# A change to a kernel

A Trainium2 kernel in raw Bass. Each change is traced through the code before it is run; then its result is given, and at the end why.

## The inputs

From the reference program:

~~~python
D_MODEL = 1024
BATCH = 1
SEQ = 1024
DEPTH = 1
DEC_BATCH = 8
DEC_SEQ = 1
PAST_LEN = 1024
PAGE_SIZE = 128
NSA_HEADS = 8
NSA_KV_HEADS = 2
NSA_GROUP = NSA_HEADS // NSA_KV_HEADS
HEAD_DIM = 64
CMP_BLOCK = 32
SEL_BLOCK = 64
TOP_N = 16
WINDOW = 512
N_KV_SLOTS = 4
QBLK = 64
SCALE = HEAD_DIM ** -0.5
NSA_WIDTH = NSA_HEADS * HEAD_DIM
KV_WIDTH = NSA_KV_HEADS * HEAD_DIM
HG_HEADS = 4
HG_DIM = 128
HG_WIDTH = HG_HEADS * HG_DIM
HG_CHUNK = 64
HG_SCALE = HG_DIM ** -0.5
REL_BUCKETS = 32
REL_MAX_DIST = 128
D_FF = 2816
CONV_W = 3
EPS = 1e-6
SPLITS = (NSA_WIDTH, 6 * KV_WIDTH, 3 * NSA_HEADS, HG_WIDTH, HG_WIDTH, HG_WIDTH, HG_WIDTH, 2 * D_MODEL)
SPLIT_IDX = tuple(int(v) for v in np.cumsum(SPLITS)[:-1])
C_IN = sum(SPLITS)
kernel_name = 'nsa_hgrn2_convffn_hybrid_step'
~~~

The reference program's inputs, by name, type and shape:

~~~text
x_prompt: float32 [1, 1024, 1024]
x_sample: float32 [8, 1, 1024]
cache_kv: float32 [1, 80, 128, 4, 2, 64]
page_table: int32 [8, 8]
state_kv_win: float32 [1, 8, 512, 2, 2, 64]
state_hgrn: float32 [1, 8, 4, 128, 128]
state_conv: float32 [1, 8, 2, 2816]
rel_table: float32 [32, 8]
hg_lb_logits: float32 [2, 512]
norm1_g: float32 [1, 1024]
w_in: float32 [1, 1024, 5400]
q_norm_g: float32 [1, 64]
k_norm_g: float32 [1, 3, 64]
phi_k_w1: float32 [1, 32, 64, 64]
phi_k_w2: float32 [1, 64, 64]
phi_v_w1: float32 [1, 32, 64, 64]
phi_v_w2: float32 [1, 64, 64]
hg_norm_g: float32 [1, 128]
w_nsa_out: float32 [1, 512, 1024]
w_hg_out: float32 [1, 512, 1024]
w_o: float32 [1, 1024, 1024]
norm2_g: float32 [1, 1024]
w_gate: float32 [1, 1024, 2816]
w_up: float32 [1, 1024, 2816]
conv_w: float32 [1, 3, 2816]
conv_b: float32 [1, 2816]
w_down: float32 [1, 2816, 1024]
~~~

## The kernel

This version passes the check below. Parts that the changes do not touch are left out, as marked.

~~~python
import concourse.bass as bass
from concourse import mybir
F32 = mybir.dt.float32
FR = mybir.dt.float32r
I32 = mybir.dt.int32
ALU = mybir.AluOpType
ACT = mybir.ActivationFunctionType
AX = mybir.AxisListType.X
P = 128
D = 1024
KD = D // P
SEQ = 1024
NS = 8
NT = SEQ + NS
TC = NT // 3
NTT = 9
HEADS, GROUPS, HD = 8, 2, 64
R = HEADS // GROUPS
HG = 512
FF = 2816
KF = FF // P
# ... lines 22 to 25 left out
def rows(tt):
    return P if tt < 8 else NS
class Core:
    def __init__(self, nc):
        self.nc = nc
        self.base = 16512
        self.top = self.base + 212800
        self.psum = nc.alloc_psum_tensor("psum", [P, 8, 512], F32)
        self.n = 0
        self.open = []
        self.turns = nc.alloc_semaphore("sp_turns")
    def low(self, name, shape, dt=F32):
        size = 4
        for s in shape[1:]:
            size *= s
        size = (size + 31) // 32 * 32
        assert self.base + size <= self.top, (name, self.base + size - self.top)
        t = self.nc.alloc_sbuf_tensor_at(name, list(shape), dt, offset=self.base)
        self.base += size
        return t
# ... lines 46 to 52 left out
        return self.nc.alloc_sbuf_tensor_at(name, list(shape), dt, offset=self.top)
    def sem(self, name):
        self.n += 1
        s = self.nc.alloc_semaphore(f"{name}_{self.n}")
        self.open.append(s)
        return s
# ... lines 59 to 62 left out
def load_and_norm(c, io, tables, early):
# ... lines 64 to 75 left out
    sq, mv, iv, rt, scaled, raw_t, norm_t, raw_a, raw_v, hi, lo = (
# ... lines 77 to 81 left out
    with nc.Block() as block:
        @block.sync
        def _(sp):
            def load(tt):
                n = rows(tt)
                if tt >= 3:
                    sp.wait_ge(raw_t, 2 * (tt - 2))
                    sp.wait_ge(scaled, tt - 2)
                at = io["x_prompt"][0, tt * P:tt * P + n, :] if tt < 8 else io["x_sample"][:, 0, :]
                sp.dma_start(xs[0:n, tt % 3, :], at).then_inc(x_in[tt % 3], 16)
            for tt in range(NTT):
                load(tt)
            early(sp)
        @block.gpsimd
        def _(pool):
            tables.pool(pool)
            for tt in range(NTT):
                n = rows(tt)
                pool.wait_ge(raw_a, tt + 1)
                pool.wait_ge(raw_v, tt + 1)
                pool.dma_start(x_v[:, :, tt * P:tt * P + n], xt[:, tt % 3, :, 0:n]).then_inc(c.spill[tt % 3], 16)
# ... lines 103 to 165 left out
        def _(pe):
# ... lines 167 to 195 left out
            pe.wait_ge(raw_a, NTT)
            pe.wait_ge(raw_v, NTT)
            pe.wait_ge(lo, 2 * NTT)
            pe.transpose(c.psum[:, 4, 0:113], ctr[0:113, :], c.ident[0:113, 0:113]).then_inc(ct_t, 1)
    c.base = low0
def three_pass(pe, out, parts, first=True, last=True):
    n = len(parts)
    for k, (wh, wl, xh, xl) in enumerate(parts):
        pe.matmul(out, wh, xh, start=(first and k == 0), stop=False)
        pe.matmul(out, wh, xl, start=False, stop=False)
        mm = pe.matmul(out, wl, xh, start=False, stop=(last and k == n - 1))
    return mm
def wait_turn(c, sp, sem, value):
    sp.wait_ge(sem, value)
    sp.sem_inc(c.turns, 1)
FF_GROUPS = (6, 6, 6, 4)
def finish(c, io, x_at, o_at):
# ... lines 213 to 216 left out
    at_ = lambda name, shape, dt, offset: nc.alloc_sbuf_tensor_at(name, list(shape), dt, offset=offset)
    raw = c.low("t_raw", [P, 2, KD, P])
    wh = c.low("t_wh", [P, 2, KD, P], FR)
    wl = c.low("t_wl", [P, 2, KD, P], FR)
    m_at = c.base
    mh = c.low("mh", [P, KD, NT], FR)
    ml = c.low("ml", [P, KD, NT], FR)
    st = c.low("conv_state", [P, KF, 2 * NS])
    tail = c.low("gate_tail", [P, KF, 2 + NS])
    t_at = c.base
# ... lines 227 to 229 left out
    c.base = t_at
# ... lines 231 to 233 left out
    c.base = low0
    row = 4 * NT
    gate = at_("gate", [P, 2 + NT], F32, t_at)
    rs = at_("rs2", [P, NT], F32, t_at + 2 * row)
    x2 = c.x2 = at_("x2b", [P, KD, NT], F32, x_at)
    gh = at_("xgh", [P, KD, NT], FR, x_at + KD * row)
    gl = at_("xgl", [P, KD, NT], FR, o_at)
    hh = at_("hh", [P, 6, NT], FR, m_at)
# ... lines 242 to 247 stand in the diff
    r_in = [c.sem(f"tr_in{i}") for i in range(2)]
    hi, raw_free = c.sem("t_hi"), c.sem("t_raw_free")
    pair, sig, m_free, merged, m_hi, m_lo = (c.sem("m_" + x) for x in ("pair", "sig", "free", "merged", "hi", "lo"))
    g_hi, g_lo, squared, summed, ssum, ms, inv, root = (
        c.sem("g_" + x) for x in ("hi", "lo", "squared", "summed", "ssum", "ms", "inv", "root"))
    cv, act_done, act_scaled, hid_done, hh_done, h_ready, h_free, tail_d = (
# ... lines 254 to 259 stand in the diff
    hg_v = io["w_hg_out"][0].rearrange("(k p) n -> p k n", p=P)
    o_v = io["w_o"][0].rearrange("(k p) n -> p k n", p=P)
    x_v = c.xt_dram.rearrange("p (k t) -> p k t", k=KD)
    g_v = io["w_gate"][0].rearrange("(k p) n -> p k n", p=P)
    u_v = io["w_up"][0].rearrange("(k p) n -> p k n", p=P)
    d_v = io["w_down"][0].rearrange("(k p) n -> p k n", p=P)
    W0, W1, W2, CB = 16, 38, 60, 82
    starts = [sum(FF_GROUPS[:g]) for g in range(len(FF_GROUPS))]
# ... lines 268 to 275 stand in the diff
            rows16 = io["state_conv"][0].rearrange("s j n -> (s j) n")
            for u in range(NM):
                ch, g = divmod(u, 2)
                at = C_MG + g * D + ch * P
                if u >= 2:
                    sp.wait_ge(raw_free, u + 1)
                sp.dma_start(raw[:, g, :, :], w_v[:, :, at:at + P]).then_inc(w_in[g], 16)
                if u == 0:
# ... lines 284 to 286 left out
                if g == 0:
                    for x in range(GROUPS):
                        sp.dma_start(wy[x * HD:(x + 1) * HD, 0, :, :], n_v[x][:, :, ch * P:(ch + 1) * P]).then_inc(y_in[0], 16)
                else:
                    sp.dma_start(wy[:, 1, :, :], hg_v[:, :, ch * P:(ch + 1) * P]).then_inc(y_in[1], 16)
# ... lines 292 to 295 left out
                if u == 12:
                    sp.dma_start(io["conv_sample"][0, :, 0, :], io["state_conv"][0, :, 1, :]).then_inc(win, 16)
            def residual(w):
                if w < 2:
                    sp.wait_ge(m_lo, 3 * KD)
                else:
                    sp.wait_ge(bank_free[w % 2], w // 2 + 1)
                sp.dma_start(res[:, w % 2, :], x_v[:, w, :]).then_inc(r_in[w % 2], 16)
            for w in range(NO):
                u = U0 + w
                sp.wait_ge(raw_free, u + 1)
                sp.dma_start(raw[:, w % 2, :, :], o_v[:, :, w * P:(w + 1) * P]).then_inc(w_in[w % 2], 16)
                if w >= 1:
                    residual(w - 1)
            residual(NO - 1)
            def load(u, b, src, at, nk):
                at = sp.snap(at)
                turn = sp.snap(u + 1)
                wait_turn(c, sp, raw_free, turn)
                sp.dma_start(raw[:, b, 0:nk, :], src[:, :, bass.ds(at, P)]).then_inc(w_in[b], 16)
            for g, n in enumerate(FF_GROUPS):
# ... lines 317 to 326 stand in the diff
            act.preload_act_table(ACT.Sigmoid)
            def high(u):
                b = u % 2
                act.wait_ge(w_in[b], 16 * (u // 2 + 1))
                if u >= U0 + 2:
                    act.wait_ge(prod[b], u // 2 - BASE + 1)
                elif u >= 2:
                    act.wait_ge(pair, 3 * (u - 2) + 3)
                act.activation(wh[:, b, :, :], raw[:, b, :, :], ACT.Copy).then_inc(hi, 1)
            def merged_high(ch):
                for t in range(3):
                    n = 3 * ch + t
                    act.wait_ge(merged, n + 1)
                    act.activation(mh[:, ch, cols(t)], gm[:, 3 * (ch % 2) + t, :], ACT.Copy).then_inc(m_hi, 1)
# ... lines 341 to 352 left out
            act.preload_act_table(ACT.Sqrt)
            for w in range(NO):
                high(U0 + w + 1)
                act.wait_ge(bank_free[w % 2], w // 2 + 2)
                if w == 0:
                    act.activation(acc[:, :], x2[:, 0, :], ACT.Square).then_inc(squared, 1)
                else:
                    if w >= 2:
                        act.wait_ge(summed, w - 1)
                    act.activation(sq[:, :], x2[:, w, :], ACT.Square).then_inc(squared, 1)
                act.activation(gh[:, w, :], x2[:, w, :], ACT.Copy, scale=c.ct[:, 8 + w:9 + w]).then_inc(g_hi, 1)
            def high_in_loop(u, b, half):
                act.wait_ge(w_in[b], half * 16 + 16)
                act.wait_ge(prod[b], half + (1 - BASE))
                act.activation(wh[:, b, :, :], raw[:, b, :, :], ACT.Copy).then_inc(hi, 1)
            def tile(g, i, first):
                h0 = units[g] // 2
                t0 = starts[g]
                high_in_loop(i * 2 + (units[g] + 1), 1, i + h0)
                if first:
                    high_in_loop(units[g] + 2, 0, h0 + 1)
                    act.wait_ge(inv, 1)
                    act.activation(rs[:, :], acc[:, :], ACT.Sqrt).then_inc(root, 1)
                    act.preload_act_table(ACT.Silu)
                act.wait_ge(bank_free[0], i + (h0 + (2 - BASE)))
                act.activation(tail[:, bass.ds(i + t0, 1), :].rearrange("p a t -> p (a t)"), gate[:, SEQ:2 + NT],
                               ACT.Copy).then_inc(tail_d, 1)
                if not first:
                    high_in_loop(i * 2 + (units[g] + 2), 0, i + (h0 + 1))
                act.wait_ge(cv, i * 6 + (6 * t0 + 12))
                act.activation(act_c[:, :], act_c[:, :], ACT.Silu).then_inc(act_done, 1)
                act.wait_ge(hid_done, i + (t0 + 1))
                act.activation(hh[:, bass.ds(i, 1), :].rearrange("p a t -> p (a t)"), hid[:, :], ACT.Copy).then_inc(hh_done, 1)
            for g, n in enumerate(FF_GROUPS):
                if g == 0:
                    tile(0, 0, True)
                with act.Fori(1 if g == 0 else 0, n) as i:
                    tile(g, i, False)
                h1 = units[g] // 2 + n
                def down_turn(i, last):
                    high_in_loop(i * 2 + (units[g] + 2 * n + 1), 1, i + h1)
                    if not last:
                        high_in_loop(i * 2 + (units[g] + 2 * n + 2), 0, i + (h1 + 1))
# ... lines 396 to 405 stand in the diff
            dve.sem_inc(bank_free[0], 1)
            dve.sem_inc(bank_free[1], 1)
            dve.sem_inc(cv, 6)
            dve.wait_ge(st_t, 1)
            dve.tensor_copy(st[:, :, :].rearrange("p k r -> p (k r)"), c.psum[:, 7, 0:KF * 16]).then_inc(st_s, 1)
            def low(u, b):
                dve.wait_ge(hi, u + 1)
                dve.tensor_tensor(wl[:, b, :, :], raw[:, b, :, :], wh[:, b, :, :].bitcast(F32), ALU.subtract).then_inc(raw_free, 1)
            def merged_low(ch):
                for t in range(3):
                    n = 3 * ch + t
                    dve.wait_ge(m_hi, n + 1)
                    dve.tensor_tensor(ml[:, ch, cols(t)], gm[:, 3 * (ch % 2) + t, :], mh[:, ch, cols(t)].bitcast(F32),
                                      ALU.subtract).then_inc(m_lo, 1)
            low(0, 0)
            for u in range(NM):
                ch, g = divmod(u, 2)
                low(u + 1, 1 - g)
                for t in range(3):
                    n = 3 * u + t
                    y = c.psum[:, 2 * (n % 4) + 1, 0:TC]
                    mine = gm[:, 3 * (ch % 2) + t, :]
                    dve.wait_ge(sig, n + 1)
                    if g == 0:
                        if ch >= 2:
                            dve.wait_ge(m_lo, 3 * (ch - 2) + t + 1)
                        dve.tensor_tensor(mine, sg[:, n % 4, :], y, ALU.mult).then_inc(m_free, 1)
                        if t == 0 and ch:
                            merged_low(ch - 1)
                    else:
                        dve.tensor_tensor(sg[:, n % 4, :], sg[:, n % 4, :], y, ALU.mult).then_inc(m_free, 1)
                        dve.wait_ge(m_free, n + 1)
                        dve.tensor_tensor(mine, mine, sg[:, n % 4, :], ALU.add).then_inc(merged, 1)
            merged_low(KD - 1)
            for w in range(NO):
                b = w % 2
                low(U0 + w + 1, 1 - b)
                dve.wait_ge(prod[b], w // 2 + 2)
                dve.wait_ge(r_in[b], 16 * (w // 2 + 1))
                dve.tensor_tensor(three(x2[:, w, :]), c.psum[:, 3 * b:3 * b + 3, 0:TC], three(res[:, b, :]), ALU.add).then_inc(bank_free[b], 1)
                if w:
                    dve.wait_ge(squared, w + 1)
                    if w >= 2:
                        dve.wait_ge(summed, w - 1)
                    dve.tensor_tensor(acc[:, :], acc[:, :], sq[:, :], ALU.add).then_inc(summed, 1)
                dve.wait_ge(g_hi, w + 1)
                dve.scalar_tensor_tensor(out=gl[:, w, :], in0=x2[:, w, :], scalar=c.ct[:, 8 + w:9 + w],
                                         in1=gh[:, w, :].bitcast(F32), op0=ALU.mult, op1=ALU.subtract).then_inc(g_lo, 1)
            def scale():
                for t in range(3):
                    dve.wait_ge(ssum, t + 1)
                    dve.tensor_scalar(rs[:, cols(t)], c.psum[:, 6 + t % 2, 0:TC], 1.0 / D, EPS, ALU.mult, ALU.add).then_inc(ms, 1)
                dve.wait_ge(ms, 3)
                dve.reciprocal(acc[:, :], rs[:, :]).then_inc(inv, 1)
            def tile(g, i, first):
                h0 = units[g] // 2
                t0 = starts[g]
                low(i * 2 + (units[g] + 1), 1)
                if first:
                    scale()
                    low(units[g] + 2, 0)
                    dve.memset(gate[:, 0:2], 0.0)
                    dve.wait_ge(root, 1)
                dve.wait_ge(prod[0], i + (h0 + (2 - BASE)))
                dve.wait_ge(cv, i * 6 + (6 * t0 + 6))
                if not first:
                    dve.wait_ge(tail_d, i + t0)
                dve.tensor_tensor(three(gate[:, 2:2 + NT]), c.psum[:, 0:3, 0:TC], three(rs[:, :]), ALU.mult).then_inc(bank_free[0], 1)
                if not first:
                    low(i * 2 + (units[g] + 2), 0)
                dve.wait_ge(bank_free[0], i + (h0 + (2 - BASE)))
                col = lambda base: c.ct[:, bass.ds(i + (t0 + base), 1)]
                srow = st[:, bass.ds(i + t0, 1), :].rearrange("p a (s j) -> p (a j) s", j=2)
                n0 = 6 * t0 + 6
                dve.tensor_scalar(act_c[:, 0:SEQ], gate[:, 0:SEQ], col(W0), col(CB), ALU.mult, ALU.add).then_inc(cv, 1)
                dve.tensor_scalar(act_c[:, SEQ:NT], srow[:, 0, :], col(W0), col(CB), ALU.mult, ALU.add).then_inc(cv, 1)
                dve.wait_ge(cv, i * 6 + (n0 + 1))
                dve.scalar_tensor_tensor(out=act_c[:, 0:SEQ], in0=gate[:, 1:SEQ + 1], scalar=col(W1), in1=act_c[:, 0:SEQ],
                                         op0=ALU.mult, op1=ALU.add).then_inc(cv, 1)
                dve.wait_ge(cv, i * 6 + (n0 + 2))
                dve.scalar_tensor_tensor(out=act_c[:, SEQ:NT], in0=srow[:, 1, :], scalar=col(W1), in1=act_c[:, SEQ:NT],
                                         op0=ALU.mult, op1=ALU.add).then_inc(cv, 1)
                dve.wait_ge(cv, i * 6 + (n0 + 3))
                dve.scalar_tensor_tensor(out=act_c[:, 0:SEQ], in0=gate[:, 2:SEQ + 2], scalar=col(W2), in1=act_c[:, 0:SEQ],
                                         op0=ALU.mult, op1=ALU.add).then_inc(cv, 1)
                dve.wait_ge(cv, i * 6 + (n0 + 4))
                dve.scalar_tensor_tensor(out=act_c[:, SEQ:NT], in0=gate[:, SEQ + 2:NT + 2], scalar=col(W2), in1=act_c[:, SEQ:NT],
                                         op0=ALU.mult, op1=ALU.add).then_inc(cv, 1)
# ... lines 494 to 496 left out
                dve.wait_ge(prod[1], i + (h0 + (2 - BASE)))
                dve.tensor_tensor(three(hid[:, :]), three(act_c[:, :]), c.psum[:, 3:6, 0:TC], ALU.mult).then_inc(hid_done, 1)
                dve.wait_ge(hid_done, i + (t0 + 1))
                dve.sem_inc(bank_free[1], 1)
                dve.wait_ge(hh_done, i + (t0 + 1))
                dve.tensor_tensor(hl[:, bass.ds(i, 1), :].rearrange("p a t -> p (a t)"), hid[:, :],
                                  hh[:, bass.ds(i, 1), :].rearrange("p a t -> p (a t)").bitcast(F32), ALU.subtract).then_inc(h_ready, 1)
            for g, n in enumerate(FF_GROUPS):
                if g:
                    dve.wait_ge(h_free, g)
                if g == 0:
                    tile(0, 0, True)
                with dve.Fori(1 if g == 0 else 0, n) as i:
                    tile(g, i, False)
                h1 = units[g] // 2 + n
                def down_turn(i, last):
                    for b in range(2):
                        if not (last and b):
                            low(i * 2 + (units[g] + 2 * n + 1 + b), 1 - b)
                        dve.wait_ge(prod[b], i + (h1 + (2 - BASE)))
                        y = x2[:, bass.ds(i * 2 + b, 1), :].rearrange("p a (u t) -> p (a u) t", u=3)
                        dve.tensor_tensor(y, y, c.psum[:, 3 * b:3 * b + 3, 0:TC], ALU.add).then_inc(bank_free[b], 1)
# ... lines 519 to 528 stand in the diff
            pe.sem_inc(prod[1], 1)
            pe.wait_ge(st_in, 16)
            for k in range(KF):
                mm = pe.transpose(c.psum[:, 7, k * 16:(k + 1) * 16], state_rows[:, k * P:(k + 1) * P], c.ident[0:16, 0:16])
            mm.then_inc(st_t, 1)
            def weights(b):
                return lambda k: (wh[:, b, k, :], wl[:, b, k, :])
            for u in range(NM):
                ch, g = divmod(u, 2)
                pe.wait_ge(raw_free, u + 3)
                for t in range(3):
# ... lines 540 to 544 left out
                    three_pass(pe, c.psum[:, 2 * (n % 4), 0:TC],
                               [(wh[:, g, k, :], wl[:, g, k, :], c.xh[:, k, cols(t)], c.xl[:, k, cols(t)]) for k in range(KD)])
                    if t == 0:
                        pe.wait_ge(y_in[g], (32 if g == 0 else 16) * (ch + 1))
# ... lines 549 to 552 left out
            def by_channel(b, xh, xl, ready, each, between=None):
                for k in range(KD):
# ... lines 555 to 557 left out
                    for t in range(3):
                        mm = three_pass(pe, c.psum[:, 3 * b + t, 0:TC], [(wh[:, b, k, :], wl[:, b, k, :], xh[:, k, cols(t)], xl[:, k, cols(t)])],
                                        first=(k == 0), last=(k == KD - 1))
                mm.then_inc(prod[b], 1)
            def by_token(b, xh, xl):
                for t in range(3):
                    mm = three_pass(pe, c.psum[:, 3 * b + t, 0:TC],
                                    [(wh[:, b, k, :], wl[:, b, k, :], xh[:, k, cols(t)], xl[:, k, cols(t)]) for k in range(KD)])
                mm.then_inc(prod[b], 1)
            for w in range(NO):
                b = w % 2
                pe.wait_ge(raw_free, U0 + w + 3)
                pe.wait_ge(bank_free[b], w // 2 + 1)
# ... lines 571 to 582 left out
            def product(u, b, half, first=False):
                pe.wait_ge(raw_free, u + 3)
                pe.wait_ge(bank_free[b], half + (1 - BASE))
                if first:
# ... lines 587 to 589 left out
            def down(u, b, half, g, n):
                pe.wait_ge(raw_free, u + 3)
                pe.wait_ge(bank_free[b], half + (1 - BASE))
                for k in range(n):
                    pe.wait_ge(h_ready, starts[g] + k + 1)
                    for t in range(3):
                        mm = three_pass(pe, c.psum[:, 3 * b + t, 0:TC], [(wh[:, b, k, :], wl[:, b, k, :], hh[:, k, cols(t)], hl[:, k, cols(t)])],
                                        first=(k == 0), last=(k == n - 1))
                mm.then_inc(prod[b], 1)
            for g, n in enumerate(FF_GROUPS):
                h0 = units[g] // 2
                if g == 0:
                    product(units[0], 0, h0, True)
                    product(units[0] + 1, 1, h0)
# ... lines 604 to 671 stand in the diff
        raw = c.low("raw" + tag, [P, 3, 512])
    wh = c.low("wh" + tag, [P, KD, 512], FR)
    wl = c.low("wl" + tag, [P, KD, 512], FR)
    first = 0 if w_in is None else 3
    if w_in is None:
        w_in = [c.sem(f"w_in{i}{tag}") for i in range(3)]
    hi, lo, used = c.sem("w_hi" + tag), c.sem("w_lo" + tag), c.sem("w_used" + tag)
    z_done, z_free = c.sem("z_done" + tag), c.sem("z_free" + tag)
    w_v = io["w_in"][0].rearrange("(k p) n -> p k n", p=P)
    steps = [(j, tt) for j in range(len(tiles)) for tt in range(NTT)]
    with nc.Block() as block:
        @block.sync
        def _(sp):
            for j, pieces in enumerate(tiles):
                for k in range(KD):
                    q = j * KD + k
                    if q < first:
                        continue
                    if q >= 3:
                        sp.wait_ge(lo, q - 2)
                    at = 0
                    for c0, w in pieces:
                        sp.dma_start(raw[:, q % 3, at:at + w], w_v[:, k, c0:c0 + w]).then_inc(w_in[q % 3], 16)
                        at += w
            if sp_end:
                sp_end(sp)
        @block.gpsimd
        def _(pool):
            for n, (j, tt) in enumerate(steps):
                pool_tile(pool, n, j, tt)
            pool_end(pool)
        counts = [0, 0, 0]
        arrived = {}
        for j, pieces in enumerate(tiles):
# ... lines 706 to 709 left out
        def _(act):
            def high(j):
                w = sum(x for _, x in tiles[j])
                for k in range(KD):
                    q = j * KD + k
                    act.wait_ge(w_in[q % 3], arrived[q])
                    if j:
                        act.wait_ge(used, (j - 1) * KD + k + 1)
                    act.activation(wh[:, k, 0:w], raw[:, q % 3, 0:w], ACT.Copy).then_inc(hi, 1)
            high(0)
            for n, (j, tt) in enumerate(steps):
                if tt == NTT - 1 and j + 1 < len(tiles):
                    high(j + 1)
                act.wait_ge(z_done, n + 1)
                act_tile(act, n, j, tt, c.psum[0:rows(tt), n % 3, :])
            act_end(act)
        @block.vector
        def _(dve):
            def low(j):
                w = sum(x for _, x in tiles[j])
                for k in range(KD):
                    q = j * KD + k
                    dve.wait_ge(hi, q + 1)
                    dve.tensor_tensor(wl[:, k, 0:w], raw[:, q % 3, 0:w], wh[:, k, 0:w].bitcast(F32), ALU.subtract).then_inc(lo, 1)
            low(0)
            for n, (j, tt) in enumerate(steps):
                if tt == NTT - 1 and j + 1 < len(tiles):
                    low(j + 1)
                dve_tile(dve, n, j, tt, c.psum[0:rows(tt), n % 3, :], z_free)
        @block.tensor
        def _(pe):
            for n, (j, tt) in enumerate(steps):
# ... lines 742 to 747 left out
                for k in range(KD):
                    if tt == 0:
                        pe.wait_ge(lo, j * KD + k + 1)
                    mm = three_pass(pe, out, [(c.xh[:, k, tok], c.xl[:, k, tok], wh[:, k, 0:w], wl[:, k, 0:w])],
                                    first=(k == 0), last=(k == KD - 1))
# ... lines 753 to 761 left out
def first_weights(c, io, spare):
    after, c.base = c.base, spare
    raw = c.low("raw_n", [P, 3, 512])
    c.base = after
    w_in = [c.sem(f"first_w{i}") for i in range(3)]
# ... lines 767 to 771 left out
def project_nsa(c, io, tables, spare, raw, w_in):
    after, c.base = c.base, spare
# ... lines 774 to 776 left out
    c.base = after
# ... lines 778 to 782 left out
    kept = c.sem("n_kept")
    c.kept = c.sem("x_kept")
# ... lines 785 to 821 left out
        j, tt = divmod(n, NTT)
# ... lines 823 to 875 left out
        j, tt = divmod(n, NTT)
# ... lines 877 to 889 left out
    def pool_tile(pool, n, j, tt):
# ... lines 891 to 900 left out
        if j == 1:
            pool.wait_ge(ready, n + 1)
            pool.wait_ge(cpy, n - NTT + 1)
            dst = (io["kv_prompt"][0, 0, tt * P:(tt + 1) * P] if tt < 8 else io["kv_sample"][0, :, 0]).rearrange("t a g d -> t (a g d)")
            pool.dma_start(dst, wk[0:m, n % 3, :]).then_inc(out[n % 3], 16)
        if j == 2 and tt >= 4:
            pool.wait_ge(ready, n + 1)
            dst = (io["win_prompt"][0, 0, (tt - 4) * P:(tt - 3) * P] if tt < 8 else io["win_sample"][0, :, 511]).rearrange("t a g d -> t (a g d)")
# ... lines 909 to 939 left out
def recurrent_mixer(c, io):
# ... lines 941 to 947 left out
    raw = c.low("r_raw", [P, 2, KD, P])
    wh = c.low("r_wh", [P, 2, KD, P], FR)
    wl = c.low("r_wl", [P, 2, KD, P], FR)
# ... lines 951 to 972 left out
    w_in = [c.sem(f"r_w_in{i}") for i in range(2)]
    v_in, m_in, so, es_out, ss_in = (c.sem("r_" + x) for x in ("v_in", "m_in", "so", "es_out", "ss_in"))
    lb_v, lb_e, zeroed = c.sem("r_lb_v"), c.sem("r_lb_e"), c.sem("r_zeroed")
    hi, lo, p_done, p_free, f_raw, f_done, q_done, k_done = (
# ... lines 977 to 997 left out
    with nc.Block() as block:
        @block.sync
        def _(sp):
            def load(u):
                kind, h = tiles[u]
                at0 = columns[kind] + h * P
                if u >= 2:
                    sp.wait_ge(lo, u - 1)
                sp.dma_start(raw[:, u % 2, :, :], w_v[:, :, at0:at0 + P]).then_inc(w_in[u % 2], 16)
# ... lines 1007 to 1031 left out
        def _(pe):
# ... lines 1033 to 1144 left out
            for hb in range(HB):
                n, half = divmod(hb, 2)
# ... lines 1147 to 1321 left out
            def low(u):
                dve.wait_ge(hi, u + 1)
                dve.tensor_tensor(wl[:, u % 2, :, :], raw[:, u % 2, :, :], wh[:, u % 2, :, :].bitcast(F32), ALU.subtract).then_inc(lo, 1)
# ... lines 1325 to 1438 left out
    c.base = low0
# ... lines 1440 to 1446 left out
def position_constants(np):
# ... lines 1448 to 1462 left out
    row, col = np.arange(P)[:, None], np.arange(P)[None, :]
# ... lines 1464 to 1474 left out
        self.c, self.io = c, io
# ... lines 1476 to 1479 left out
        self.S = {x: c.sem("pt_" + x) for x in ("small", "mm", "v", "w", "all", "wts")}
    def weights(self, pool):
        c, io = self.c, self.io
# ... lines 1483 to 1488 left out
        c, io, S = self.c, self.io, self.S
# ... lines 1490 to 1496 left out
        c, io, S = self.c, self.io, self.S
# ... lines 1498 to 1507 left out
        c, S = self.c, self.S
# ... lines 1509 to 1514 left out
        c, S = self.c, self.S
# ... lines 1516 to 1543 left out
        self.S = {x: c.sem("cm_" + x + tag) for x in ("p1", "h", "p2", "sq", "p3", "mv", "iv", "rt", "ck", "cv", "ckc")}
    def pe_first(self, pe, n, part=0, parts=1):
        S, nb = self.S, self.nb
# ... lines 1547 to 1558 left out
        S, nb, b2 = self.S, self.nb, self.bank + 1
# ... lines 1560 to 1568 left out
        S, nb = self.S, self.nb
# ... lines 1570 to 1572 left out
        S, nb = self.S, self.nb
# ... lines 1574 to 1576 left out
        S, nb, b2 = self.S, self.nb, self.bank + 1
# ... lines 1578 to 1585 left out
        S = self.S
# ... lines 1587 to 1589 left out
        S, nb = self.S, self.nb
# ... lines 1591 to 1597 left out
def attend_prompt(c, io):
# ... lines 1599 to 1610 left out
        def _(pe):
            comp.pe_first(pe, 0)
            comp.pe_second(pe, 0)
            comp.pe_third(pe, 0)
        @block.scalar
        def _(act):
            comp.act_first(act, 0)
            comp.act_second(act, 0)
            comp.act_third(act, 0)
        @block.vector
        def _(dve):
            dve.memset(bt[:, :, 0:256], 0.0)
            comp.dve(dve, 0)
            keep_sample_rows(c, dve)
        @block.sync
        def _(sp):
            toeplitz = bass.AP(c.strip_dram.tensor, P - 1, [[383, P], [384 * P, HEADS], [1, 256]])
            sp.dma_start(bt[:, :, 256:512], toeplitz).then_inc(bt_in, 16)
            sp.wait_ge(bt_in, 16)
    c.base = p_at
# ... lines 1631 to 1642 left out
    S = {x: c.sem("a_" + x) for x in ("init", "qk", "red", "ex", "tp", "ev_a", "ev_v", "pv", "rc", "gt", "om", "oa")}
# ... lines 1644 to 1656 left out
    def steps(u):
# ... lines 1658 to 1660 left out
        ch = chunks(u + 1)
# ... lines 1662 to 1689 left out
    with nc.Block() as block:
        @block.tensor
        def _(pe):
# ... lines 1693 to 1738 left out
            def values(u, i):
# ... lines 1740 to 1745 left out
                for x, (kind, k, g) in enumerate(gs[i]):
                    lo = slice(g * HD, (g + 1) * HD)
                    if kind == "s":
                        v, m, b, last = c.v_sel[:, k, lo], P, 1, k == qt
                    elif kind == "w":
                        v, m, b, last = c.v_win[:, k0 + k, lo], P, 2, k == nw - 1
                    else:
                        v, m, b, last = cv[0:ncmp, 0, lo], ncmp, 0, True
# ... lines 1754 to 1767 left out
        def _(dve):
# ... lines 1769 to 1819 left out
                dve.tensor_copy(pt[0:m, G % 3, 0:len(gr) * P], c.psum[0:m, TB + G % 2, 0:len(gr) * P]).then_inc(S["ev_v"], 1)
# ... lines 1821 to 1827 left out
            first = c.gates[:, 0, :].rearrange("p (h b) -> p h b", b=3)[:, :, 0]
# ... lines 1829 to 1880 left out
        def _(sp):
            sp.wait_ge(c.kept, 32)
            for n in range(4):
                sp.dma_start(c.w1k[32 * n:32 * n + 32, :, :], io["phi_k_w1"][0]).then_inc(early, 16)
            for x in range(NS * 8):
                page = sp.value_load(c.pages[0:1, x:x + 1], min_val=0, max_val=io["cache_kv"].shape[1] - 1)
                sp.dma_start(c.cmp_pages[:, x, :], pg_flat[bass.ds(page, 1), :, 0:256].rearrange("o t c -> (o t) c")).then_inc(early, 16)
            sp.wait_ge(early, 16 * (4 + NS * 8))
        @block.gpsimd
        def _(pool):
            for u in range(NU):
                qt, r = divmod(u, R)
                o = c.o_nsa[:, r, qt * P:(qt + 1) * P]
                t = tmp[:, u % 2, :]
                pool.wait_ge(S["om"], u + 1)
                pool.tensor_tensor(t[:, 0:P], t[:, 0:P], t[:, P:2 * P], ALU.add).then_inc(S["oa"], 1)
                pool.wait_ge(S["oa"], 2 * u + 1)
                pool.tensor_tensor(o, t[:, 0:P], t[:, 2 * P:3 * P], ALU.add).then_inc(S["oa"], 1)
    c.base = low0
def attend_samples(c, io):
# ... lines 1901 to 1919 left out
    S = {x: c.sem("d_" + x) for x in ("pg2", "w1v", "tp", "ea", "ev", "wt", "we", "sc", "p1", "h", "p2", "copied", "sq", "p3", "mv", "iv",
                                      "rt", "ck", "xback")}
    sel_sp = [c.sem(f"d_sel_sp{i}") for i in range(NS)]
    sel_pool = [c.sem(f"d_sel_pool{i}") for i in range(NS)]
    w_in = [c.sem(f"d_win{i}") for i in range(2)]
# ... lines 1925 to 1927 left out
    row = lambda s: slice(32 * (s % 4), 32 * (s % 4) + 32)
# ... lines 1929 to 1934 left out
        def _(sp):
            for s in range(NS):
                for p in range(0, 8, 2):
                    load_page(sp, c.pages, s * 8 + p, sel_sp)
            sp.wait_ge(S["p1"], 2)
            sp.dma_start(c.xh[:, :, :].bitcast(F32).rearrange("p k t -> p (k t)"), c.xh_dram).then_inc(S["xback"], 16)
            sp.dma_start(c.xl[:, :, :].bitcast(F32).rearrange("p k t -> p (k t)"), c.xl_dram).then_inc(S["xback"], 16)
        @block.gpsimd
        def _(pool):
            for s in range(NS):
                for p in range(1, 8, 2):
                    load_page(pool, c.pages, s * 8 + p, sel_pool)
# ... lines 1947 to 1975 left out
        def _(dve):
            for s in range(NS):
                dve.wait_ge(S["tp"], 2 * s + 2)
                if s >= 2:
                    dve.wait_ge(S["sc"], s // 2)
                dve.tensor_copy(kst[:, s % 2, 512:1024], c.psum[:, TB, :]).then_inc(S["ev"], 1)
                dve.wait_ge(S["wt"], s + 1)
                dve.tensor_copy(kwt[:, s % 2, :], c.psum[:, TB, :]).then_inc(S["we"], 1)
            dve.wait_ge(S["p3"], 1)
            dve.tensor_scalar(t[:, 0, :], c.psum[:, 3, 0:NB], 1.0 / HD, EPS, ALU.mult, ALU.add).then_inc(S["mv"], 1)
            dve.wait_ge(S["mv"], 1)
            dve.reciprocal(t[:, 1, :], t[:, 0, :]).then_inc(S["iv"], 1)
            dve.wait_ge(S["rt"], 1)
            dve.scalar_tensor_tensor(out=ckt[:, :], in0=t[:, 2, :], scalar=c.ckg[:, 0:1], in1=t[:, 0, :],
                                     op0=ALU.mult, op1=ALU.mult).then_inc(S["ck"], 1)
# ... lines 1991 to 2052 left out
    c.base = low1
# ... lines 2054 to 2071 left out
        def _(sp):
            for s in range(NS):
                sp.dma_start(vw[:, s, :, :], kw_v[s, :, :, P:256]).then_inc(vw_in, 16)
            sp.wait_ge(S["xback"], 32)
# ... lines 2076 to 2185 left out
    c.base = low0
def program(nc, io):
    c = Core(nc)
    c.xt_dram = nc.dram_tensor("xt_copy", (P, KD * NT), F32, kind="Internal").ap()
    c.ident = c.low("ident", [P, P])
# ... lines 2191 to 2221 left out
    raw, w_in, early = first_weights(c, io, onsa_at)
    load_and_norm(c, io, tables, early)
    c.base = low_nsa
# ... lines 2225 to 2236 left out
    c.base = low_p
# ... lines 2238 to 2240 left out
    c.base = low_nsa
# ... lines 2242 to 2244 left out
    c.base = low_nsa
    low_hg = low_after_onsa
    c.base = low_hg
# ... lines 2248 to 2251 left out
    c.base = low_h
# ... lines 2253 to 2272 left out
    arrays, io = {}, {}
# ... lines 2274 to 2277 left out
        io[name] = nc.dram_tensor("in_" + name, a.shape, mybir.dt.from_np(a.dtype), kind="ExternalInput").ap()
    for name, shape in _OUTS:
        io[name] = nc.dram_tensor("out_" + name, shape, F32, kind="ExternalOutput").ap()
# ... lines 2281 to 2283 left out
~~~

## The check

Each version is built for the chip and then run in the instruction-level simulator with its race detector on. The run must end, and the outputs must be finite and agree with the reference within bounds. A version can fail by a data race, a semaphore race, a deadlock, NaN or inf, wrong values, a read of memory that it has not written, or a refusal by the build. The simulator fills memory that was never written with NaN and refuses most reads of bytes that still belong to an earlier tile.

## Change 1, to the kernel above

~~~diff
--- before.py
+++ after.py
@@ -242,6 +242,10 @@
     hl = at_("hl", [P, 6, NT], FR, m_at + KD * row)
     act_c = at_("act_c", [P, NT], F32, m_at + 6 * row)
     hid = at_("hid", [P, NT], F32, m_at + 7 * row)
+    dh = at_("down_high", [P, KD - 2, 4, P], FR, x_at + KD * row)
+    dl = at_("down_low", [P, KD - 2, 4, P], FR, x_at + KD * row + (KD - 2) * 4 * P * 4)
+    ys = at_("ys", [P, 3, D], F32, o_at + 4 * row)
+    rows_out = at_("rows_out", [2 + NS, FF], F32, o_at)
     state_rows = at_("state_rows", [2 * NS, FF], F32, m_at + (KD + 5) * row)
     w_in = [c.sem(f"tw_in{i}") for i in range(2)]
     y_in = [c.sem(f"ty_in{i}") for i in range(2)]
@@ -254,6 +258,10 @@
         c.sem("f_" + x) for x in ("cv", "act", "act_scaled", "hid", "hh", "h_ready", "h_free", "tail"))
     bank_free = [c.sem(f"f_bank_free{i}") for i in range(2)]
     prod = [c.sem(f"f_prod{i}") for i in range(2)]
+    w_up = [c.sem(f"tw_up{i}") for i in range(2)]
+    dn, dn_free, yt, ev_a, ev_v, tail_t, tail_s, tail_out = (
+        c.sem(x) for x in ("dn", "dn_free", "yt", "yev_a", "yev_v", "tail_t", "tail_s", "tail_out"))
+    out = [c.sem(f"y_out{i}") for i in range(3)]
     win, st_in, st_t, st_s = c.sem("win_out"), c.sem("st_in"), c.sem("st_t"), c.sem("st_s")
     w_v = io["w_in"][0].rearrange("(k p) n -> p k n", p=P)
     n_v = io["w_nsa_out"][0].rearrange("(g r d) n -> g d r n", g=GROUPS, r=R)
@@ -268,8 +276,13 @@
     units = [F0 + 2 * starts[g] + KD * g for g in range(len(FF_GROUPS))]
     GEND = len(FF_GROUPS) - 1
     BASE = NM // 2
+    NL = FF_GROUPS[GEND]
+    UL = units[GEND] + 2 * NL
+    RANGES = ((0, 384), (384, 768), (768, NT))
+    turns = [[0, 1, 2], [3, 4, 5], [6, 7, 8]]
     cols = lambda t: slice(t * TC, (t + 1) * TC)
     three = lambda x: x.rearrange("p (u t) -> p u t", u=3)
+    last = lambda ring, kept, d: ring[:, d, 0:NL, :] if d < 2 else kept[:, d - 2, :, :]
     with nc.Block() as block:
         @block.sync
         def _(sp):
@@ -317,10 +330,29 @@
                 with sp.Fori(0, n) as i:
                     load(i * 2 + units[g], 0, g_v, i * P + starts[g] * P, KD)
                     load(i * 2 + (units[g] + 1), 1, u_v, i * P + starts[g] * P, KD)
-                with sp.Fori(0, KD // 2) as i:
-                    for b in range(2):
-                        load(i * 2 + (units[g] + 2 * n + b), b, d_v[:, starts[g]:starts[g] + n, :],
-                             i * (2 * P) + b * P, n)
+                if g < GEND:
+                    with sp.Fori(0, KD // 2) as i:
+                        for b in range(2):
+                            load(i * 2 + (units[g] + 2 * n + b), b, d_v[:, starts[g]:starts[g] + n, :],
+                                 i * (2 * P) + b * P, n)
+            for d in range(KD):
+                upper = (d // 2) % 2
+                sp.wait_ge(raw_free, UL + d + 1 if d < 2 else UL + d - 1)
+                sp.dma_start(raw[:, d % 2, 4 * upper:4 * upper + NL, :], d_v[:, KF - NL:KF, d * P:(d + 1) * P])\
+                  .then_inc((w_up if upper else w_in)[d % 2], 16)
+            for tt in range(NTT):
+                n = rows(tt)
+                sp.wait_ge(ev_a, tt + 1)
+                sp.wait_ge(ev_v, tt + 1)
+                dst = io["y_prompt"][0, tt * P:tt * P + n, :] if tt < 8 else io["y_sample"][:, 0, :]
+                sp.dma_start(dst, ys[0:n, tt % 3, :]).then_inc(out[tt % 3], 16)
+                if tt == 2:
+                    sp.wait_ge(tail_s, 6)
+                    sp.dma_start(io["conv_prompt"][0, 0], rows_out[0:2, 0:FF]).then_inc(tail_out, 16)
+                    sp.dma_start(io["conv_sample"][0, :, 1, :], rows_out[2:10, 0:FF]).then_inc(tail_out, 16)
+            for i in range(3):
+                sp.wait_ge(out[i], 48)
+            sp.wait_ge(tail_out, 32)
             sp.wait_ge(win, 16 * 9)
         @block.scalar
         def _(act):
@@ -396,10 +428,31 @@
                 if g < GEND:
                     with act.Fori(0, KD // 2) as i:
                         down_turn(i, False)
+            def last_high(d):
+                u = UL + d
+                upper = (d // 2) % 2
+                if upper:
+                    act.wait_ge(w_up[d % 2], 16 * (d // 4 + 1))
                 else:
-                    with act.Fori(0, KD // 2 - 1) as i:
-                        down_turn(i, False)
-                    down_turn(KD // 2 - 1, True)
+                    act.wait_ge(w_in[d % 2], 16 * (UL // 2 + 1 + d // 4))
+                act.wait_ge(prod[1 if d >= 2 else d], UL // 2 - BASE + 1)
+                act.activation(last(wh, dh, d), raw[:, d % 2, 4 * upper:4 * upper + NL, :], ACT.Copy).then_inc(hi, 1)
+            def tail_rows(j):
+                act.wait_ge(tail_t, j + 1)
+                w = min(4, KF - 4 * j) * P
+                act.activation(rows_out[:, 4 * j * P:4 * j * P + w], c.psum[0:10, 4 + j % 4, 0:w], ACT.Copy).then_inc(tail_s, 1)
+            def store(tt):
+                n = rows(tt)
+                if tt >= 3:
+                    act.wait_ge(out[tt % 3], 16 * (tt // 3))
+                act.wait_ge(yt, 2 * tt + 1)
+                act.activation(ys[0:n, tt % 3, 0:512], c.psum[0:n, 4 + 2 * (tt % 2), :], ACT.Copy).then_inc(ev_a, 1)
+            for d in range(1, KD):
+                last_high(d)
+                if d >= 2:
+                    tail_rows(d - 2)
+            for tt in range(NTT):
+                store(tt)
         @block.vector
         def _(dve):
             dve.sem_inc(raw_free, 2)
@@ -519,10 +572,28 @@
                 if g < GEND:
                     with dve.Fori(0, KD // 2) as i:
                         down_turn(i, False)
-                else:
-                    with dve.Fori(0, KD // 2 - 1) as i:
-                        down_turn(i, False)
-                    down_turn(KD // 2 - 1, True)
+            def last_low(d):
+                upper = (d // 2) % 2
+                dve.wait_ge(hi, UL + d + 1)
+                dve.tensor_tensor(last(wl, dl, d), raw[:, d % 2, 4 * upper:4 * upper + NL, :], last(wh, dh, d).bitcast(F32),
+                                  ALU.subtract).then_inc(raw_free, 1)
+            def store(tt):
+                n = rows(tt)
+                if tt >= 3:
+                    dve.wait_ge(out[tt % 3], 16 * (tt // 3))
+                dve.wait_ge(yt, 2 * tt + 2)
+                dve.tensor_copy(ys[0:n, tt % 3, 512:1024], c.psum[0:n, 5 + 2 * (tt % 2), :]).then_inc(ev_v, 1)
+            for r, (a, b) in enumerate(RANGES):
+                for ch in range(KD):
+                    n = KD * r + ch
+                    if r == 0 and ch + 1 < KD:
+                        last_low(ch + 1)
+                    dve.wait_ge(dn, n + 1)
+                    dve.tensor_tensor(x2[:, ch, a:b], x2[:, ch, a:b], c.psum[:, n % 4, 0:b - a], ALU.add).then_inc(dn_free, 1)
+                    if r and ch in (3, 5, 7):
+                        store(turns[r - 1][(ch - 3) // 2])
+            for tt in turns[2]:
+                store(tt)
         @block.tensor
         def _(pe):
             pe.sem_inc(prod[0], 1)
@@ -604,68 +675,57 @@
                 with pe.Fori(1 if g == 0 else 0, n) as i:
                     for b in range(2):
                         product(i * 2 + (units[g] + b), b, i + h0)
-                with pe.Fori(0, KD // 2) as i:
-                    for b in range(2):
-                        down(i * 2 + (units[g] + 2 * n + b), b, i + (h0 + n), g, n)
-                pe.sem_inc(h_free, 1)
-    c.base = t_at
-    store_y(c, io, tail, m_at)
+                if g < GEND:
+                    with pe.Fori(0, KD // 2) as i:
+                        for b in range(2):
+                            down(i * 2 + (units[g] + 2 * n + b), b, i + (h0 + n), g, n)
+                    pe.sem_inc(h_free, 1)
+            def turn_tail(j):
+                if j >= 4:
+                    pe.wait_ge(tail_s, j - 3)
+                else:
+                    pe.wait_ge(tail_d, KF)
+                for k in range(4 * j, min(4 * j + 4, KF)):
+                    mm = pe.transpose(c.psum[0:10, 4 + j % 4, (k % 4) * P:(k % 4 + 1) * P], tail[:, k, :], c.ident[:, :])
+                mm.then_inc(tail_t, 1)
+            def turn_y(tt, half):
+                n = rows(tt)
+                if tt < 2:
+                    pe.wait_ge(tail_s, 6)
+                else:
+                    pe.wait_ge(ev_v if half else ev_a, tt - 1)
+                for j in range(4):
+                    mm = pe.transpose(c.psum[0:n, 4 + 2 * (tt % 2) + half, j * P:(j + 1) * P],
+                                      x2[:, 4 * half + j, tt * P:tt * P + n], c.ident[:, :])
+                mm.then_inc(yt, 1)
+            for r, (a, b) in enumerate(RANGES):
+                for ch in range(KD):
+                    n = KD * r + ch
+                    if r == 0:
+                        pe.wait_ge(raw_free, UL + ch + 3)
+                    if n >= 4:
+                        pe.wait_ge(dn_free, n - 3)
+                    else:
+                        pe.wait_ge(bank_free[0], UL // 2 - BASE + 1)
+                        pe.wait_ge(bank_free[1], UL // 2 - BASE + 1)
+                    for k in range(NL):
+                        if n == 0:
+                            pe.wait_ge(h_ready, KF - NL + k + 1)
+                        mm = three_pass(pe, c.psum[:, n % 4, 0:b - a],
+                                        [(last(wh, dh, ch)[:, k, :], last(wl, dl, ch)[:, k, :], hh[:, k, a:b], hl[:, k, a:b])],
+                                        first=(k == 0), last=(k == NL - 1))
+                    mm.then_inc(dn, 1)
+                    if r == 0 and ch >= 2:
+                        turn_tail(ch - 2)
+                    if r and ch >= 2:
+                        if ch == 2:
+                            pe.wait_ge(dn_free, KD * r)
+                        turn_y(turns[r - 1][(ch - 2) // 2], ch % 2)
+            pe.wait_ge(dn_free, 3 * KD)
+            for tt in turns[2]:
+                turn_y(tt, 0)
+                turn_y(tt, 1)
     c.base = low0
-def store_y(c, io, tail, r_at):
-    nc = c.nc
-    ys = c.low("ys", [P, 3, D])
-    rows_out = nc.alloc_sbuf_tensor_at("rows_out", [2 + NS, FF], F32, offset=r_at)
-    yt, ev_a, ev_v, tail_t, tail_s, tail_out = (c.sem(x) for x in ("yt", "yev_a", "yev_v", "tail_t", "tail_s", "tail_out"))
-    out = [c.sem(f"y_out{i}") for i in range(3)]
-    with nc.Block() as block:
-        @block.tensor
-        def _(pe):
-            for tt in range(NTT):
-                n = rows(tt)
-                for half in range(2):
-                    u = 2 * tt + half
-                    if u >= 8:
-                        pe.wait_ge(ev_v if half else ev_a, (u - 8) // 2 + 1)
-                    for j in range(4):
-                        mm = pe.transpose(c.psum[0:n, u % 8, j * P:(j + 1) * P], c.x2[:, 4 * half + j, tt * P:tt * P + n], c.ident[:, :])
-                    mm.then_inc(yt, 1)
-            pe.wait_ge(ev_a, 8)
-            pe.wait_ge(ev_v, 8)
-            for k in range(KF):
-                mm = pe.transpose(c.psum[0:10, 2 + k // 4, (k % 4) * P:(k % 4 + 1) * P], tail[:, k, :], c.ident[:, :])
-            mm.then_inc(tail_t, 1)
-        @block.scalar
-        def _(act):
-            for tt in range(NTT):
-                n = rows(tt)
-                if tt >= 3:
-                    act.wait_ge(out[tt % 3], 16 * (tt // 3))
-                act.wait_ge(yt, 2 * tt + 1)
-                act.activation(ys[0:n, tt % 3, 0:512], c.psum[0:n, (2 * tt) % 8, :], ACT.Copy).then_inc(ev_a, 1)
-        @block.vector
-        def _(dve):
-            for tt in range(NTT):
-                n = rows(tt)
-                if tt >= 3:
-                    dve.wait_ge(out[tt % 3], 16 * (tt // 3))
-                dve.wait_ge(yt, 2 * tt + 2)
-                dve.tensor_copy(ys[0:n, tt % 3, 512:1024], c.psum[0:n, (2 * tt + 1) % 8, :]).then_inc(ev_v, 1)
-            dve.wait_ge(tail_t, 1)
-            dve.tensor_copy(rows_out[:, 0:FF], c.psum[0:10, 2:8, :].rearrange("p b n -> p (b n)")[:, 0:FF]).then_inc(tail_s, 1)
-        @block.sync
-        def _(sp):
-            for tt in range(NTT):
-                n = rows(tt)
-                sp.wait_ge(ev_a, tt + 1)
-                sp.wait_ge(ev_v, tt + 1)
-                dst = io["y_prompt"][0, tt * P:tt * P + n, :] if tt < 8 else io["y_sample"][:, 0, :]
-                sp.dma_start(dst, ys[0:n, tt % 3, :]).then_inc(out[tt % 3], 16)
-            sp.wait_ge(tail_s, 1)
-            sp.dma_start(io["conv_prompt"][0, 0], rows_out[0:2, 0:FF]).then_inc(tail_out, 16)
-            sp.dma_start(io["conv_sample"][0, :, 1, :], rows_out[2:10, 0:FF]).then_inc(tail_out, 16)
-            for i in range(3):
-                sp.wait_ge(out[i], 48)
-            sp.wait_ge(tail_out, 32)
 def project_tokens(c, io, tag, tiles, act_tile, dve_tile, pe_tile, pool_tile, act_end, pe_end, pool_end, raw=None, w_in=None, sp_end=None):
     nc = c.nc
     if raw is None:
~~~

### Trace

1. The diff, in order.
 - New tiles: `dh`, `dl` at `x_at + KD * row` (the bytes of `gh`), `ys` at `o_at + 4 * row` and `rows_out` at `o_at` (the bytes of `gl`).
 - New semaphores `w_up`, `dn`, `dn_free`, `yt`, `ev_a`, `ev_v`, `tail_t`, `tail_s`, `tail_out`, `out`. New constants `NL`, `UL`, `RANGES`, `turns`, and the helper `last`.
 - SP: the last group's down loads become eight half-slot DMAs into `raw[:, d % 2, 4 * upper:...]`; output stores follow.
 - Act: `last_high(1..7)`, `tail_rows`, `store`.
 - DVE: `last_low(1..7)`, adds by range, `store`.
 - PE: no `down` for group 3; range products on banks 0-3, turns on banks 4-7. `store_y` goes.

2. Numbers. `NM`=16 and eight output units give `F0`=24 (their defining lines are not shown, but the wait counts fit). `starts`=0,6,12,18; `units`=24,44,64,84; `BASE`=8; `NL`=4; `UL`=92. Bytes: `row`=4128. `dh` is 6·4·128·4=12288 and `dl` the same, 24576 in all against 33024 of `gh`. `rows_out` is 11264, under 4·4128=16512; `ys` is 12288, ending at 28800 of 33024. All fit.

3. Are `gh` and `gl` dead when overwritten? `last_high(d)` for d≥2 waits `prod[1]` ≥ 46-8+1=39. `prod[1]` counts 1 initial, 4 output units, 6+4+6+4+6+4 and 4, which is 39 after product 91. So `dh` is written after the last read of `gh`; `dl` follows through `hi`. `rows_out` and `ys` follow PE transposes issued after product 91, and the Trainium skill's TensorE page has matmuls complete in program order. Dead in time.

4. DMA counts. `w_in[0]` has had 46 loads before unit 92, so d=0 brings it to 16·47 and d=4 to 16·48, as `16 * (UL // 2 + 1 + d // 4)` asks. `w_up[0]` gets 16 at d=2 and 32 at d=6. d=4 waits `raw_free` ≥ 95, which is `low(92)` done (the initial 2 plus 93), so d=0 and d=4 never share `w_in[0]` in flight. Those counts agree.

5. Slot reuse on SP. d=0 waits `raw_free` ≥ 93 (`low(90)` done); d=1 waits 94 (`low(91)` done). d=2 has `upper`=1 and waits `UL + d - 1`=93, already met. It is issued right behind d=1 and writes `raw[:, 0, 4:8, :]`. The earlier full-width user of slot 0, unit 90, is finished. Does any later reader touch slot 0's upper half before d=2 is meant to be read?

6. Who converts d=0? The act loop is `for d in range(1, KD)`, so unit 92 is converted in group 3's final `tile`: i=3 calls `high_in_loop(i * 2 + (units[g] + 2), 0, ...)`, u=6+86=92. Its body reads `raw[:, b, :, :]`, all eight k blocks of slot 0, not four. It waits `w_in[0]` ≥ (46)·16+16=752 (d=0 landed) and `prod[0]` ≥ 46-7=39. Neither depends on d=2, whose semaphore is `w_up[0]`. DVE likewise runs `low(92, 0)`, reading `raw[:, b, :, :]` entire, after `hi` ≥ 93.

7. Could something order d=2 either way? For d=2 after the readers, SP would need `raw_free` ≥ 95; it has only 94 from d=1's wait. For the readers after d=2, act or DVE would need `w_up[0]` ≥ 16; the first such wait is in `last_high(2)`, later in act's program. Being on the same queue as d=0 gives no order: the Trainium skill's DMA page says only the full completion semaphore does, and d=0's semaphore says nothing of d=2. So the DMA write of `raw[:, 0, 4:8, :]` is unordered with act's read in unit 92 and DVE's read in `low(92, 0)`. After `low(91)` act still has a gate tail copy before that read, so d=2's transfer can well be under way then. The old down loads wrote `0:nk` of a slot only after its full reader had finished, so no such overlap existed.

8. Does the stale or torn half matter to values? `last(wh, dh, 0)` takes `ring[:, 0, 0:NL, :]`, and d=2 goes to `dh` from a later read. Upper blocks 4:8 of `wh`/`wl` slot 0 are not read again. Values stay right; the access conflict remains. Slot 1's counterpart, d=3 against `last_high(1)`, is clean: that one reads `0:4` only, and `low(91)` is finished.

9. Deadlock check of the tail. PE ch=0 needs `raw_free` ≥ 95, from the tile; ch=1 needs `last_low(1)`, run by DVE before `dn` ≥ 1. Act's `tail_rows(0)` waits `tail_t` ≥ 1, posted after PE ch=2, which needs `last_low(2)`, run at DVE ch=1. `last_low(3)` needs `hi` after `tail_rows(0)`, which is by then served. At ch=6, `turn_tail(4)` waits `tail_s` ≥ 1. Six `tail_rows` meet `tail_s` ≥ 6. It moves.

10. PSUM. n<4 waits both `bank_free` ≥ 39, reached by the last tile's gate multiply and `dve.sem_inc(bank_free[1], 1)`. n≥4 waits `dn_free` n-3 for bank n%4. Banks 4-7: tt<2 waits `tail_s` ≥ 6, later tt wait `ev` ≥ tt-1. A product of 384 fp32 is 1536 bytes, within a bank. Act reads even banks and DVE odd ones. No collision.

11. Output turns. r=1 turns token tiles 0-2 (columns below 384) after `dn_free` ≥ 8; r=2 turns 3-5 after 16; the rest after 24. DVE stores at ch 3, 5, 7, each following PE's second half. `ys` reuse waits `out` ≥ 16·(tt//3). `tail` waits `tail_d` ≥ 22. `h_ready` waits reach 22 for `hl`. All consistent.

12. Weighing: everything else closes, while the d=2 DMA into `raw[:, 0, 4:8, :]` has no ordering with the full-slot reads of unit 92. The values would survive, so the forecast is a data race report on `t_raw`, with the small remaining chance that the detector sees no overlap.

Verdict before the run: it fails with a data race (chance of passing: 8 in 100).

### Result

The version failed with a data race.

~~~text
RaceCondition: Single-core race (core 0)
READ(t_raw_14595) without proper synchronization with prior op WRITE(t_raw_14595) that updates tw_up0_219 to 16, but this READ only waited on tw_up0_219 >= 0 since its last clear or decrement (95 increments before that are not counted). The prior op is SDMA packets on HWDGE queue of SP (qSPDynamicHW) engines 0,1,2,3,4,5,6,7,8,9,10,11,12,13,14,15 (#325 on engine 0).
Prior Instruction I-14923 :  SP DMACopy wait:S[t_raw_free_192]>=93 out=[dt.float32@t_raw_14595_set+512:[[2048, 128], [128, 4], [1, 128]]] in=[dt.float32@in_w_down_set+2359552:[[1024, 128], [131072, 4], [1, 128]]] queue=qSPDynamicHW mode=Copy oob_is_err=True cce_op=AluOpType.bypass single_packet=False ant_dge_precooked=True  update:S[tw_up0_219]+=16
Current Instruction I-15565 : ACT Activation wait:S[f_prod0_217]>=R[Activation_tmp_15545] out=[dt.float32r@t_wh_14596_set:[[2048, 128], [1, 1024]]] in=[dt.float32@t_raw_14595_set:[[2048, 128], [1, 1024]], 0, 1, 0] func=ActivationFunctionType.Copy  update:S[t_hi_191]++1
~~~

## Trying a fix

Steps 5 to 7 found it. The prior DMACopy, waiting `raw_free` >= 93 and raising `tw_up0_219`, is d=2; the current activation, reading 1024 elements of `t_raw`, is unit 92. The DMA needs 95, `low(92)` done. Step 8 and the later counts clear the other upper halves.

~~~diff
--- before.py
+++ after.py
@@ -338,5 +338,5 @@
             for d in range(KD):
                 upper = (d // 2) % 2
-                sp.wait_ge(raw_free, UL + d + 1 if d < 2 else UL + d - 1)
+                sp.wait_ge(raw_free, UL + d + 1 if d < 3 else UL + d - 1)
                 sp.dma_start(raw[:, d % 2, 4 * upper:4 * upper + NL, :], d_v[:, KF - NL:KF, d * P:(d + 1) * P])\
                   .then_inc((w_up if upper else w_in)[d % 2], 16)
~~~

At d=2 SP now waits for 95, the initial 2 plus units 0 to 92, so both full-slot readers are finished. Unit 92 needs only d=0, so no wait cycle arises; d=3 still waits for 94 and d=4 for 95. No space or count changes. The remaining risk is a second fault in the new tail that this early stop hid, though its waits close on recount. Chance of passing: 88 in 100.

The patched version passed the check.

The run confirms that a wait of 95 for d=2 clears the race and that no later fault was hidden in the simulator; the patched version was not run on a chip. The patch cures the fault for the check. It gives up the overlap of d=2, and of d=3 queued behind it, with unit 92's conversion; d=4 already waited for 95. The forecast's "No space or count changes" is wrong on counts: d=2's awaited count rises from 93 to 95.

## Why change 1 failed

The deciding rule, that overlapping accesses, at least one of them a write, with no order between them fail even where the values survive, is the checker's and the message's. Before the change each load into a slot waited for the full-width reader of its previous unit, and nothing else wrote that slot until its own reader had finished. By the code a chip keeps right values: `last` takes `ring[:, d, 0:NL, :]`, so torn blocks 4 to 7 of `wh` and `wl` are never used (not run).

On a chip. Only the checker objects to this; by the code and the pages no harm to the result on a chip follows (not run).

The trace in hindsight. Steps 5 to 7 decided it: the wait of 93, the full-slot read of unit 92, and no wait on `w_up[0]` before `last_high(2)`. Recounted, 92, 93, 94, 95, 752 and 39 hold.

Step 10 is false in "Act reads even banks and DVE odd ones": that holds only for the `store` calls. `tail_rows` has act read banks 4, 5, 6, 7, 4, 5, and DVE's adds read 0 to 3. `tail_rows` and the adds use different banks, and `tail_rows` and the `store` calls stay apart in time, since `turn_y` waits `tail_s` ≥ 6.

`NM`=16 and `F0`=24 rested on left-out lines; the message's 93 fits them. The result settles step 12's doubt whether the detector sees the overlap. The patched version's pass supports steps 3, 4, 9 and 11 in the simulator. No second fault was named.

To carry over. When a ring slot is split into halves with their own semaphores and an earlier wait, check that every remaining reader of that slot, including a prefetch inside the preceding loop's last trip, reads only its half, has finished before the other half is loaded, or, where it does not need the old bytes, waits for that load.
